# A change to a kernel

A Trainium2 kernel in raw Bass for eight cores. Each change is traced through the code before it is run; then its result is given, and at the end why.

## The inputs

From the reference program:

~~~python
D_MODEL = 1024
BATCH = 8
SEQ = 4096
DEPTH = 1
GLA_HEADS = 4
GLA_DK = 128
GLA_DV = 256
GLA_QK_W = GLA_HEADS * GLA_DK
GLA_V_W = GLA_HEADS * GLA_DV
GATE_RANK = 16
GATE_NORM = 16.0
CHUNK = 64
CONV_W = 1024
CONV_WIDTH = 3
MIX_W = GLA_V_W + CONV_W
SPLITS = [GLA_QK_W, GLA_QK_W, GLA_V_W, GLA_V_W, GATE_RANK, GATE_RANK,
          CONV_W, CONV_W, CONV_W, CONV_W]
IN_W = sum(SPLITS)
EPS = 1e-6
def setup_inputs(seed: int = 0) -> dict:
    key = jax.random.key(seed)
    ks = jax.random.split(key, 14)
    nrm = lambda k_, shp, sc: jax.random.normal(k_, shp, jnp.float32) * sc
    return {
        "x": nrm(ks[0], (BATCH, SEQ, D_MODEL), 1.0),
        "norm_g": 1.0 + nrm(ks[1], (DEPTH, D_MODEL), 0.02),
        "w_in": nrm(ks[2], (DEPTH, D_MODEL, IN_W), D_MODEL ** -0.5),
        "w_gk_f": nrm(ks[3], (DEPTH, GATE_RANK, GLA_QK_W), GATE_RANK ** -0.5),
        "b_gk_f": nrm(ks[4], (DEPTH, GLA_QK_W), 0.1),
        "w_gk_b": nrm(ks[5], (DEPTH, GATE_RANK, GLA_QK_W), GATE_RANK ** -0.5),
        "b_gk_b": nrm(ks[6], (DEPTH, GLA_QK_W), 0.1),
        "gla_norm_g": 1.0 + nrm(ks[7], (DEPTH, GLA_DV), 0.02),
        "conv_w": nrm(ks[8], (DEPTH, CONV_WIDTH, CONV_W), CONV_WIDTH ** -0.5),
        "conv_b": nrm(ks[9], (DEPTH, CONV_W), 0.02),
        "w_out": nrm(ks[10], (DEPTH, MIX_W, D_MODEL), MIX_W ** -0.5),
        "final_g": 1.0 + nrm(ks[11], (D_MODEL,), 0.02),
    }
~~~

## The kernel

This version passes the check below. Parts that the changes do not touch are left out, as marked.

~~~python
import numpy as np
from contextlib import ExitStack
import concourse.bass as bass
import concourse.mybir as mybir
from concourse.bass_utils import run_bass_kernel_spmd
F32 = mybir.dt.float32
BF16 = mybir.dt.bfloat16
I16 = mybir.dt.int16
AF = mybir.ActivationFunctionType
ALU = mybir.AluOpType
D = 1024
KC = 8
NH = 4
IN_W = 7200
EPS = 1e-6
# ... lines 16 to 46 stand in the diff
        fills[bank] += 1
        fill_no[key] = (bank, fills[bank])
    def first_part(h, n):
        lo, hi = 4 * U_END[h], 4 * U_END[h + 1]
# ... lines 51 to 53 left out
    for t in range(NT):
# ... lines 55 to 62 stand in the diff
                number(6, ("Y", h * 16 - 2))
                number(6, ("Y", h * 16 - 1))
            if j < NG:
                r = h * NG + j
                number(0, ("gkf", r))
# ... lines 68 to 93 left out
        for half in range(2):
            number(2 * (t % 2) + half, ("out", 2 * t + half))
    with ExitStack() as st:
        def sb(name, shape, dt, stack=st, side=None):
            return stack.enter_context(nc.sbuf_tensor(name, shape, dt, side=side))
        def sem(name):
            return st.enter_context(nc.semaphore(name))
        ps = st.enter_context(nc.psum_tensor("ps", [128, 8, 512], F32))
        psh = ps.bitcast(BF16)
# ... lines 103 to 113 stand in the diff
        stat = sb("stat", [128, 64], F32, side="right")
        stat_t = sb("stat_t", [128, 16], F32, side="right")
        Dall = sb("Dall", [128, 2, NT], F32, side="right")
        junk_o = sb("junk_o", [128, 256], BF16, side="right")
        T = [sb("T%d" % i, [128, 256], F32, side="right") for i in range(2)]
        with ExitStack() as p1:
            gexp = sb("gexp", [128, KC, 128], F32, p1, "right")
            junk_x = sb("junk_x", [128, D], BF16, p1, "right")
            xt = [sb("xt%d" % i, [128, D], F32, p1, "right") for i in range(6)]
            xn = [sb("xn%d" % i, [128, D], BF16, p1, "right") for i in range(4)]
# ... lines 124 to 129 left out
        with ExitStack() as p4:
# ... lines 131 to 133 left out
            wo = sb("wo", [128, 16, D], BF16, p4)
            r4 = [sb("r4_%d" % i, [128, D], F32, p4) for i in range(3)]
# ... lines 136 to 145 stand in the diff
        t2r = [sb("t2r%d" % i, [128, 4, 256], F32) for i in range(2)]
# ... lines 147 to 155 left out
        with ExitStack() as pf:
            hcs = [sb("hcs%d" % i, [128, 512], F32, pf) for i in range(2)]
            u = [sb("u%d" % i, [128, 514], F32, pf) for i in range(3)]
            sgz = [sb("sgz%d" % i, [128, 512], F32, pf) for i in range(3)]
            t1 = [sb("t1_%d" % i, [128, 512], F32, pf) for i in range(2)]
            yc = [sb("yc%d" % i, [128, 512], BF16, pf) for i in range(2)]
            sf = [sb("sf%d" % i, [128, 256], BF16, pf) for i in range(4)]
# ... lines 163 to 169 stand in the diff
        free_s = [sem("bank%d_evacuated" % b) for b in range(8)]
# ... lines 171 to 179 stand in the diff
        s_sp, s_cum, s_E, s_Ei, s_D = sem("sp_done"), sem("cum_done"), sem("E_done"), sem("Ei_done"), sem("Dall_done")
        s_v, s_sg, s_att = sem("v_done"), sem("sg_steps"), sem("att_f_copied")
        s_To, s_sbs, s_sf = sem("odd_bwd_state_done"), sem("sbs_done"), sem("sf_done")
# ... lines 183 to 190 stand in the diff
        s_fin = sem("final_done")
        s_out = [sem("out_stored%d" % i) for i in range(3)]
        def full(key):
            bank, no = fill_no[key]
            return full_s[bank], no
# ... lines 196 to 204 stand in the diff
        def tile_cols(t):
# ... lines 206 to 209 left out
        def group_of(r):
            return NG - 1 - r % NG
        with nc.Block() as block:
            @block.tensor
            def _(e):
                def before(key):
                    bank, no = fill_no[key]
                    if no > 1:
                        e.wait_ge(free_s[bank], no - 1)
# ... lines 219 to 233 stand in the diff
                    b = before(("lr", g))
                    if g == 0:
                        e.wait_ge(s_wlr, 16)
                    e.wait_ge(*free(("x", 4 * g + 2)))
                    e.wait_ge(*free(("x", 4 * g + 3)))
                    for k in range(KC):
                        ins = e.matmul(ps[0:32, b, :], lhsT=wlr[:, k, :], rhs=hT[:, g, k, :], start=(k == 0), stop=(k == KC - 1))
                    ins.then_inc(full_s[b], 1)
# ... lines 242 to 257 stand in the diff
                    def gates(r):
                        tok = slice(group_of(r) * 512, (group_of(r) + 1) * 512)
                        if r == 0:
                            e.wait_ge(s_wg, 32)
                            e.wait_ge(*free(("lr", NG - 1)))
                        b = before(("gkf", r))
                        e.matmul(ps[:, b, :], lhsT=wg[:, 0, hc], rhs=lrT[:, tok], start=True, stop=True).then_inc(full_s[b], 1)
                        b = before(("gkb", r))
                        e.matmul(ps[:, b, :], lhsT=wg[:, 1, hc], rhs=lrT[:, tok], start=True, stop=True).then_inc(full_s[b], 1)
# ... lines 267 to 287 stand in the diff
                                e.wait_ge(*free(("S", h * NT - 2)))
                        for j in range(2):
# ... lines 290 to 296 stand in the diff
                        e.wait_ge(*free(("k", r)))
                        for j in range(4):
                            e.transpose(psh[:, b, j * 128:(j + 1) * 128], kb[:, j * 128:(j + 1) * 128], ident[:])
                        for j in range(4):
                            ins = e.transpose(psh[:, b, 512 + j * 128:512 + (j + 1) * 128], kf[:, j * 128:(j + 1) * 128], ident[:])
                        ins.then_inc(full_s[b], 1)
                    def scores(which, r):
                        b = before((which, r))
                        e.wait_ge(*free(("q", r)))
                        for j in range(2):
# ... lines 307 to 310 left out
                            ins = e.matmul(ps[:, b, 256 + j * 128:256 + (j + 1) * 128], lhsT=kb[:, tt * 128:(tt + 1) * 128],
# ... lines 312 to 397 left out
                def out_mm(t, half, cs):
                    g, tt = t // 4, t % 4
                    key = ("out", 2 * t + half)
                    if cs[0] == 8:
                        before(key)
                    if cs[0] == 8 and tt == 0 and half == 0:
# ... lines 404 to 413 stand in the diff
                            lhsT = yt[g % 2][:, c, tt * 128:(tt + 1) * 128]
                        ins = e.matmul(ps[:, b, :], lhsT=lhsT, rhs=wo[:, wo_at(c), half * 512:(half + 1) * 512],
                                       start=(c == 8), stop=(c == 7))
                    if cs[-1] == 7:
                        ins.then_inc(full_s[b], 1)
# ... lines 419 to 444 left out
            def _(e):
# ... lines 446 to 452 left out
                def conv_part(p):
                    i, part = divmod(p, 4)
                    if part == 0:
                        e.wait_ge(*full(("conv", p)))
                        if i >= 2:
                            e.wait_ge(*free(("conv", 4 * (i - 2) + 1)))
                        e.activation(out=hcs[i % 2][:], in_=ps[:, CONV_BANK[0], :], func=AF.Copy).then_inc(free_s[CONV_BANK[0]], 1)
                    elif part == 2:
# ... lines 461 to 486 stand in the diff
                    h = r // NG
                    e.wait_ge(*full(("gkf", r)))
                    if r % NG == 0:
                        e.wait_ge(*free(("conv", 4 * (U_END[h] - 1) + 1)))
# ... lines 491 to 529 left out
                for h in range(NH):
# ... lines 531 to 549 left out
                    if h < NH - 1:
                        e.wait_ge(*free(("k", r)))
                        e.wait_ge(s_D, 2 * (r + 1))
                        for n in range(NT):
                            if n:
# ... lines 555 to 560 stand in the diff
                    ss, lnv, rstd = tile_cols(t)
                    e.activation(out=junk_r[:], in_=r4[t % 3][:], func=AF.Square, accum_out=ss).then_inc(s_tss, 1)
                    e.wait_ge(s_tss, t + 1)
                    e.activation(out=lnv, in_=ss, func=AF.Ln, bias=EPS, scale=1.0 / D).then_inc(s_tln, 1)
# ... lines 565 to 580 left out
            def _(e):
                def conv_part(p):
                    i, part = divmod(p, 4)
                    b = CONV_BANK[part]
                    s = sgz[i % 3]
                    if part:
# ... lines 587 to 592 stand in the diff
                        e.tensor_tensor(out=s[:], in0=ps[:, b, :], in1=s[:], op=ALU.mult).then_inc(free_s[b], 1)
# ... lines 594 to 628 stand in the diff
                    if r % NG == 0:
                        e.wait_ge(s_tc, U_END[r // NG])
# ... lines 631 to 784 left out
                def final(t):
                    e.wait_ge(s_trstd, t + 1)
                    if t == 0:
                        e.wait_ge(s_fg, 16)
                    r = r4[t % 3]
                    e.scalar_tensor_tensor(out=r[:], in0=r[:], scalar=tile_cols(t)[2], in1=fg[:],
                                           op0=ALU.mult, op1=ALU.mult).then_inc(s_fin, 1)
# ... lines 792 to 797 stand in the diff
                resid(1, 0)
# ... lines 799 to 814 left out
            def _(e):
# ... lines 816 to 818 left out
                                pattern=[[-1, 128]], channel_multiplier=1).then_inc(s_cst, 1)
# ... lines 820 to 840 stand in the diff
                e.memset(rm[:, 0:512:128], 0.0).then_inc(s_cst, 1)
# ... lines 842 to 844 left out
                e.dma_start(out=wg[0:16, 0, :], in_=w_gk_f_d).then_inc(s_wg, 16)
# ... lines 846 to 892 stand in the diff
                    e.tensor_copy(out=Dall[:, 0, 4 * g:4 * g + 4], in_=E[:, 0, 127:512:128]).then_inc(s_D, 1)
                    e.tensor_copy(out=Dall[:, 1, 4 * g:4 * g + 4], in_=E[:, 1, 0:512:128]).then_inc(s_D, 1)
                def bwd_casts(which, r):
                    g = group_of(r)
# ... lines 897 to 907 left out
                def fwd_cast(h, n):
                    i = h * NT + n
                    e.wait_ge(*free(("S", i)))
                    if n >= 3:
                        e.wait_ge(*full(("O", i - 3)))
                    e.tensor_scalar(out=sf[(n + 1) % 4][:], in0=T[n % 2][:], scalar1=Dall[:, 0, n:n + 1], scalar2=None,
                                    op0=ALU.mult).then_inc(s_sf, 1)
# ... lines 915 to 927 stand in the diff
                    for r in range(r0 + 1, r0 + NG):
                        j = r - r0
                        decay_ends(r)
# ... lines 931 to 938 stand in the diff
                    bwd_casts("S_hi", r)
                    if h < NH - 1:
# ... lines 941 to 954 stand in the diff
                    e.dma_start(out=out_d[t * 128:(t + 1) * 128, :], in_=r4[t % 3][:]).then_inc(s_out[t % 3], 16)
# ... lines 956 to 970 left out
# ... lines 971 to 1001 stand in the diff
                    e.wait_ge(*free(("vz_hi", r)))
                    e.wait_ge(*free(("vz_lo", r)))
# ... lines 1004 to 1009 left out
                def store_y(m):
                    h, g = m // 16, m % 16 // 2
# ... lines 1012 to 1024 stand in the diff
                            e.wait_ge(s_ycst[i], 8 * UNITS)
                            e.wait_ge(s_yst[i], 8 * (NH - 1) * NG)
                    if g < 2:
                        e.wait_ge(*full(("vz_lo", NH * NG - 3 + 2 * g)))
# ... lines 1029 to 1033 left out
                def load_x4(t):
                    if t >= 3:
                        for half in range(2):
                            e.wait_ge(*free(("out", 2 * (t - 3) + half)))
                    e.dma_start(out=x4[t % 3][:], in_=x_d[t * 128:(t + 1) * 128, :]).then_inc(s_x4[t % 3], 16)
                for h in range(NH):
# ... lines 1040 to 1051 stand in the diff
                                load_t2(h, n // 4 + 1)
                            for p in range(first_part(h, n - 1), first_part(h, n)):
# ... lines 1054 to 1063 stand in the diff
                    load_x4(t)
# ... lines 1065 to 1079 left out
def kernel(x, norm_g, w_in, w_gk_f, b_gk_f, w_gk_b, b_gk_b, gla_norm_g, conv_w, conv_b, w_out, final_g):
    x = np.asarray(x, dtype=np.float32)
    B, S, _ = x.shape
    if S not in _NC_CACHE:
# ... lines 1084 to 1093 stand in the diff
        m = dict(shared)
        m["x"] = np.ascontiguousarray(x[b])
# ... lines 1096 to 1098 left out
~~~

## The check

Each version is built for the chip and then run in the instruction-level simulator with its race detector on. The run must end, and the outputs must be finite and agree with the reference within bounds. A version can fail by a data race, a semaphore race, a deadlock, NaN or inf, wrong values, a read of memory that it has not written, or a refusal by the build. The simulator fills memory that was never written with NaN and refuses most reads of bytes that still belong to an earlier tile. The race detector takes semaphore waits and drains, with what follows from them, as order. Queue order serves between TensorE's matmuls and transposes, except in the row-tile case below; on another engine it does not order a compute instruction's write after an earlier compute instruction's read, whatever the distance. It also counts as data races, when nothing orders them, two engines on one PSUM bank and 32-partition quadrant, reads included; two matmuls from different row tiles of one tiling mode into one bank and quadrant; and two Pool instructions in which different Q7 cores both read or both write the same 16 partitions, the cores being counted from each operand's start partition. A wait on an engine's compute instruction covers its earlier compute instructions. Most reads of SBUF or PSUM bytes last written under another tensor's name are refused, padding included.

## Change 1, to the kernel above

~~~diff
--- before.py
+++ after.py
@@ -16,31 +16,53 @@
 OQ, OK_, OV, OZA, OLR, OB, OC, OH, OZC = 0, 512, 1024, 2048, 3072, 3104, 4128, 5152, 6176
 QSCALE = 128.0 ** -0.5
 CONV_OFF = (OH, OC, OZC, OB)
+NCOL = 50
 CONV_BANK = (2, 3, 0, 1)
+SCALE_AT = (18, 19, 21, 22, 24, 25, 27, 28)
 def build(S=4096):
     NT = S // 128
     NG = S // 512
     UNITS = KC * NG
-    U_END = (NG, 3 * NG, 5 * NG, 8 * NG)
+    U_END = (2 * NG, 4 * NG, 6 * NG, 8 * NG)
     nc = bass.Bass("TRN2", target_bir_lowering=False, dynamic_dma_scratch_size=8192)
     x_d = nc.dram_tensor("x", [S, D], F32, kind="ExternalInput").ap()
-    norm_g_d = nc.dram_tensor("norm_g", [D], F32, kind="ExternalInput").ap()
-    w_in_d = nc.dram_tensor("w_in", [D, IN_W], F32, kind="ExternalInput").ap()
+    cols_d = nc.dram_tensor("cols", [128, NCOL], F32, kind="ExternalInput").ap()
+    w_cv_d = nc.dram_tensor("w_cv", [KC, 128, 4 * KC * 128], F32, kind="ExternalInput").ap()
+    w_hd_d = nc.dram_tensor("w_hd", [NH, 128, KC * 768], F32, kind="ExternalInput").ap()
+    w_lr_d = nc.dram_tensor("w_lr", [128, KC * 32], F32, kind="ExternalInput").ap()
     w_gk_f_d = nc.dram_tensor("w_gk_f", [16, 512], F32, kind="ExternalInput").ap()
-    b_gk_f_d = nc.dram_tensor("b_gk_f", [512], F32, kind="ExternalInput").ap()
     w_gk_b_d = nc.dram_tensor("w_gk_b", [16, 512], F32, kind="ExternalInput").ap()
-    b_gk_b_d = nc.dram_tensor("b_gk_b", [512], F32, kind="ExternalInput").ap()
-    gng_d = nc.dram_tensor("gla_norm_g", [256], F32, kind="ExternalInput").ap()
-    conv_w_d = nc.dram_tensor("conv_w", [3, D], F32, kind="ExternalInput").ap()
-    conv_b_d = nc.dram_tensor("conv_b", [D], F32, kind="ExternalInput").ap()
     w_out_d = nc.dram_tensor("w_out", [2048, D], F32, kind="ExternalInput").ap()
     final_g_d = nc.dram_tensor("final_g", [D], F32, kind="ExternalInput").ap()
     out_d = nc.dram_tensor("out", [S, D], F32, kind="ExternalOutput").ap()
     yT_d = nc.dram_tensor("yT_scratch", [16, 128, S], BF16, kind="Internal").ap()
+    wos_d = nc.dram_tensor("wos_scratch", [128, 8, D], BF16, kind="Internal").ap()
     t2_d = nc.dram_tensor("t2_scratch", [NH, NG, 128, 1024], F32, kind="Internal").ap()
-    w_in_v = w_in_d.rearrange("(k p) c -> p k c", p=128)
     w_out_v = w_out_d.rearrange("(c p) d -> p c d", p=128)
     yT_v = yT_d.rearrange("c p s -> p c s")
+    def unit_at(i):
+        if i < 2 * NG:
+            return i % 2, i // 2
+        return i // NG, i % NG
+    def unit_of(c, g):
+        return 2 * g + c if c < 2 else c * NG + g
+    def unit_before(i):
+        return i - (2 if i < 2 * NG else 1)
+    def summed_with(i):
+        g = unit_at(i)[1]
+        return ([unit_before(i)] if g else []) + ([i] if g == NG - 1 else [])
+    sum_order = [j for i in range(UNITS) for j in summed_with(i)]
+    sum_no = {j: k for k, j in enumerate(sum_order)}
+    halo_no, halos = {}, 0
+    for i in range(UNITS):
+        g = unit_at(i)[1]
+        halos += 1
+        if g:
+            halos += 1
+            halo_no[unit_before(i)] = halos
+        if g == NG - 1:
+            halos += 1
+            halo_no[i] = halos
     fill_no = {}
     fills = [0] * 8
     def number(bank, key):
@@ -55,8 +77,8 @@
         number(4 + t % 2, ("x", t))
     for g in range(NG):
         number(6, ("lr", g))
-        for part in range(4):
-            number(CONV_BANK[part], ("conv", 4 * g + part))
+    for p in range(4 * U_END[0]):
+        number(CONV_BANK[p % 4], ("conv", p))
     for h in range(NH):
         for j in range(NG + 1):
             if j == 0 and h:
@@ -103,11 +125,10 @@
         ident = sb("ident", [128, 128], BF16, side="right")
         pmask = sb("pmask", [128, 2, 128], BF16, side="right")
         rm = sb("rm", [128, 512], F32, side="right")
-        gcol = sb("gcol", [128, KC], F32, side="right")
-        gngc = sb("gngc", [128, 2], F32, side="right")
+        cols = sb("pcols", [128, NCOL], F32, side="right")
+        gcol, gngc, bgk = cols[:, 0:8], cols[:, 8:10], cols[:, 10:18]
+        cw, cb = cols[:, 18:42], cols[:, 42:50]
         nbias = sb("nbias", [128, 8], F32, side="right")
-        cw = sb("cw", [128, 3, KC], F32, side="right")
-        cb = sb("cb", [128, KC], F32, side="right")
         wg = sb("wg", [32, 2, 512], BF16, side="right")
         lrT = sb("lrT", [32, S], BF16, side="right")
         wlr = sb("wlr", [128, KC, 32], BF16, side="right")
@@ -136,10 +157,8 @@
             fg = sb("fg", [128, D], F32, p4)
             x4 = [sb("x4_%d" % i, [128, D], F32, p4) for i in range(3)]
         hT = sb("hT", [128, NG, KC, 512], BF16)
-        wc = [sb("wc%d" % i, [128, KC, 4, 128], BF16) for i in range(2)]
-        wq = sb("wq", [128, KC, 128], BF16)
-        wk = sb("wk", [128, KC, 128], BF16)
-        wvz = sb("wvz", [128, KC, 512], BF16)
+        wc = [sb("wc%d" % i, [128, 4, KC, 128], BF16) for i in range(2)]
+        whd = sb("whd", [128, KC, 768], BF16)
         with ExitStack() as p5:
             junk_r = sb("junk_r", [128, D], BF16, p5)
         ystg = [sb("ystg%d" % i, [128, 2, 512], BF16) for i in range(2)]
@@ -163,7 +182,7 @@
             ytok = [sb("ytok%d" % i, [128, 256], BF16, pf) for i in range(4)]
         with ExitStack() as py:
             y3 = sb("y3", [128, 2, S], BF16, py)
-        wst = [r4[0], r4[1], r4[2], fg]
+        wob = r4[1].bitcast(BF16)
         def wo_at(c):
             return (4, 0, 12, 8)[c // 4] + c % 4
         full_s = [sem("bank%d_filled" % b) for b in range(8)]
@@ -171,9 +190,10 @@
         s_cst, s_ld, s_wg, s_wlr = sem("const_set"), sem("const_loaded"), sem("wg_loaded"), sem("wlr_loaded")
         s_nb, s_gexp = sem("nbias_done"), sem("gexp_done")
         s_x = [sem("x_loaded%d" % i) for i in range(6)]
-        s_ss, s_ln, s_rstd, s_xn = sem("sumsq_done"), sem("ln_done"), sem("rstd_done"), sem("xn_done")
-        s_wc = [[sem("wc%d_%d_loaded" % (i, j)) for j in range(4)] for i in range(2)]
-        s_wq, s_wk, s_wvz = sem("wq_loaded"), sem("wk_loaded"), sem("wvz_loaded")
+        s_ss, s_ln, s_rstd = sem("sumsq_done"), sem("ln_done"), sem("rstd_done")
+        s_xa, s_xd = sem("xn_left_done"), sem("xn_right_done")
+        s_wc = [sem("wc%d_loaded" % i) for i in range(2)]
+        s_whd = sem("whd_loaded")
         s_sgz, s_halo = sem("sgz_steps"), sem("halo_done")
         s_ta, s_tb, s_tc, s_yc = sem("tap1_done"), sem("tap0_done"), sem("tap2_done"), sem("yc_done")
         s_ycst = [sem("yc_stored%d" % i) for i in range(2)]
@@ -183,8 +203,9 @@
         s_t2st = [sem("t2_stored%d" % i) for i in range(2)]
         s_t2ld = [sem("t2_loaded%d" % i) for i in range(2)]
         s_yst = [sem("ystg_stored%d" % i) for i in range(2)]
-        s_wst = [sem("w_out_staged%d" % i) for i in range(4)]
-        s_wos, s_wol, s_fg = sem("w_out_scaled"), [sem("w_out_loaded%d" % i) for i in range(2)], sem("fg_loaded")
+        s_wst, s_wos, s_fg = sem("w_out_staged"), sem("w_out_scaled"), sem("fg_loaded")
+        s_wost = [sem("w_out_kept%d" % i) for i in range(2)]
+        s_wol = [sem("w_out_loaded%d" % i) for i in range(4)]
         s_yt = [sem("yt_loaded%d" % i) for i in range(2)]
         s_x4 = [sem("x4_loaded%d" % i) for i in range(3)]
         s_tss, s_tln, s_trstd = sem("tile_sumsq_done"), sem("tile_ln_done"), sem("tile_rstd_done")
@@ -196,9 +217,6 @@
         def free(key):
             bank, no = fill_no[key]
             return free_s[bank], no
-        def halos_of(i):
-            c, g = divmod(i, NG)
-            return 16 * c + (2 * g + 3 if g < NG - 1 else 16)
         def stat_cols(i):
             o = 4 * (i % 16)
             return stat[:, o:o + 1], stat[:, o + 1:o + 2], stat[:, o + 2:o + 3]
@@ -219,15 +237,15 @@
                     return bank
                 def conv_part(p):
                     i, part = divmod(p, 4)
-                    c, g = divmod(i, NG)
+                    c, g = unit_at(i)
                     b = before(("conv", p))
-                    if g == 0:
-                        e.wait_ge(s_wc[c % 2][part], 16 * (c // 2 + 1))
+                    if g == 0 and part == 0:
+                        e.wait_ge(s_wc[c % 2], 16 * (c // 2 + 1))
                     if c == 0 and part == 0:
                         e.wait_ge(*free(("x", 4 * g + 2)))
                         e.wait_ge(*free(("x", 4 * g + 3)))
                     for k in range(KC):
-                        ins = e.matmul(ps[:, b, :], lhsT=wc[c % 2][:, k, part, :], rhs=hT[:, g, k, :],
+                        ins = e.matmul(ps[:, b, :], lhsT=wc[c % 2][:, part, k, :], rhs=hT[:, g, k, :],
                                        start=(k == 0), stop=(k == KC - 1))
                     ins.then_inc(full_s[b], 1)
                 def lowrank(g):
@@ -242,16 +260,18 @@
                 e.wait_ge(s_cst, 2)
                 for t in range(NT):
                     b = before(("x", t))
-                    e.wait_ge(s_xn, t + 1)
+                    e.wait_ge(s_xa, t + 1)
+                    e.wait_ge(s_xd, t + 1)
                     for c in range(KC):
                         ins = e.transpose(psh[:, b, c * 128:(c + 1) * 128], xn[t % 4][:, c * 128:(c + 1) * 128], ident[:])
                     ins.then_inc(full_s[b], 1)
                     if t >= 4:
                         if t % 4 == 0:
                             lowrank(t // 4 - 1)
-                        conv_part(t - 4)
+                        conv_part(2 * (t - 4))
+                        conv_part(2 * (t - 4) + 1)
                 lowrank(NG - 1)
-                for p in range(4 * NG - 4, 4 * NG):
+                for p in range(2 * (NT - 4), 2 * NT):
                     conv_part(p)
                 for h in range(NH):
                     hc = slice(h * 128, (h + 1) * 128)
@@ -267,21 +287,18 @@
                     def q_proj(r):
                         b = before(("q", r))
                         if r % NG == 0:
-                            e.wait_ge(s_wq, 16 * (h + 1))
+                            e.wait_ge(s_whd, 16 * (h + 1))
                         for k in range(KC):
-                            ins = e.matmul(ps[:, b, :], lhsT=wq[:, k, :], rhs=hT[:, group_of(r), k, :], start=(k == 0), stop=(k == KC - 1))
+                            ins = e.matmul(ps[:, b, :], lhsT=whd[:, k, 0:128], rhs=hT[:, group_of(r), k, :], start=(k == 0), stop=(k == KC - 1))
                         ins.then_inc(full_s[b], 1)
                     def k_proj(r):
                         b = before(("k", r))
-                        if r % NG == 0:
-                            e.wait_ge(s_wk, 16 * (h + 1))
                         for k in range(KC):
-                            ins = e.matmul(ps[:, b, :], lhsT=wk[:, k, :], rhs=hT[:, group_of(r), k, :], start=(k == 0), stop=(k == KC - 1))
+                            ins = e.matmul(ps[:, b, :], lhsT=whd[:, k, 128:256], rhs=hT[:, group_of(r), k, :], start=(k == 0), stop=(k == KC - 1))
                         ins.then_inc(full_s[b], 1)
                     def vz_proj(which, r):
                         b = before((which, r))
                         if r % NG == 0:
-                            e.wait_ge(s_wvz, 32 * (h + 1))
                             if which == "vz_hi":
                                 e.wait_ge(*free(("O", h * NT - 1) if h else ("x", NT - 1)))
                             elif h:
@@ -290,7 +307,7 @@
                             tt = (2 if which == "vz_hi" else 0) + j
                             for k in range(KC):
                                 ins = e.matmul(ps[:, b + j, :], lhsT=hT[:, group_of(r), k, tt * 128:(tt + 1) * 128],
-                                               rhs=wvz[:, k, :], start=(k == 0), stop=(k == KC - 1))
+                                               rhs=whd[:, k, 256:768], start=(k == 0), stop=(k == KC - 1))
                         ins.then_inc(full_s[b], 1)
                     def key_transposes(r):
                         b = before(("T", r))
@@ -404,10 +421,8 @@
                         e.wait_ge(s_yt[g % 2], 64 * (g // 2 + 1))
                     b = fill_no[key][0]
                     for c in cs:
-                        if t == 0 and half == 0 and c in (8, 12):
-                            e.wait_ge(s_wol[(c - 8) // 4], 16)
-                        if t == 0 and half == 0 and c == 0:
-                            e.wait_ge(s_wos, 8)
+                        if t == 0 and half == 0 and c % 4 == 0:
+                            e.wait_ge(s_wol[c // 4], 16)
                         if c in (6, 7):
                             lhsT = y3[:, c - 6, t * 128:(t + 1) * 128]
                         else:
@@ -461,26 +476,31 @@
                         s = sgz[i % 3]
                         e.wait_ge(*full(("conv", p)))
                         if i >= 3:
-                            e.wait_ge(s_yc, i - 2)
+                            e.wait_ge(s_yc, sum_no[i - 3] + 1)
                         e.activation(out=s[:], in_=ps[:, CONV_BANK[2], :], func=AF.Exp, scale=-1.0).then_inc(s_sgz, 1)
                         e.wait_ge(s_sgz, 3 * i + 1)
                         e.activation(out=s[:], in_=s[:], func=AF.Ln, bias=1.0, scale=1.0).then_inc(s_sgz, 1)
                         e.wait_ge(s_sgz, 3 * i + 2)
                         e.activation(out=s[:], in_=s[:], func=AF.Exp, scale=-1.0).then_inc(s_sgz, 1)
+                def lr_evac(g):
+                    e.wait_ge(*full(("lr", g)))
+                    e.activation(out=lrT[:, g * 512:(g + 1) * 512], in_=ps[0:32, 6, :], func=AF.Copy).then_inc(free_s[6], 1)
                 for t in range(NT):
                     e.wait_ge(s_x[t % 6], 16 * (t // 6 + 1))
                     rms_rstd(t, xt[t % 6][:], D, junk_x[:])
+                    if t >= 4:
+                        e.wait_ge(*full(("x", t - 4)))
+                    e.wait_ge(s_rstd, t + 1)
+                    e.activation(out=xn[t % 4][:, 0:512], in_=xt[t % 6][:, 0:512], func=AF.Copy, scale=stat_cols(t)[2]).then_inc(s_xa, 1)
                     if t >= 6:
-                        conv_part(t - 6)
-                    if t >= 6 and t % 4 == 2:
-                        g = t // 4 - 1
-                        e.wait_ge(*full(("lr", g)))
-                        e.activation(out=lrT[:, g * 512:(g + 1) * 512], in_=ps[0:32, 6, :], func=AF.Copy).then_inc(free_s[6], 1)
-                for p in range(NT - 6, NT - 4):
+                        if t % 4 == 2:
+                            lr_evac(t // 4 - 1)
+                        conv_part(2 * (t - 6))
+                        conv_part(2 * (t - 6) + 1)
+                for p in range(2 * (NT - 6), 2 * (NT - 4)):
                     conv_part(p)
-                e.wait_ge(*full(("lr", NG - 1)))
-                e.activation(out=lrT[:, S - 512:S], in_=ps[0:32, 6, :], func=AF.Copy).then_inc(free_s[6], 1)
-                for p in range(NT - 4, NT):
+                lr_evac(NG - 1)
+                for p in range(2 * (NT - 4), 2 * NT):
                     conv_part(p)
                 e.wait_ge(s_nb, 1)
                 def gate_sp(r):
@@ -555,6 +575,13 @@
                                 out_rstd(h * NT + n - 1)
                             for p in range(first_part(h, n), first_part(h, n + 1)):
                                 conv_part(p)
+                            if h == NH - 2 and n in SCALE_AT:
+                                c = SCALE_AT.index(n)
+                                e.wait_ge(s_wst, 16 * (c + 1))
+                                if c >= 2:
+                                    e.wait_ge(s_wost[c % 2], 16 * (c // 2))
+                                e.activation(out=wob[:, (c % 2) * D:(c % 2 + 1) * D], in_=r4[0][:], func=AF.Copy,
+                                             scale=gngc[:, c % 2:c % 2 + 1]).then_inc(s_wos, 1)
                 def tile_rstd(t):
                     for half in range(2):
                         e.wait_ge(*free(("out", 2 * t + half)))
@@ -587,6 +614,8 @@
                         e.wait_ge(*full(("conv", p)))
                     if part == 1:
                         e.wait_ge(*free(("conv", p - 1)))
+                        if i >= 3:
+                            e.wait_ge(s_tc, sum_no[i - 3] + 1)
                         e.tensor_tensor(out=u[i % 3][:, 1:513], in0=ps[:, b, :], in1=hcs[i % 2][:], op=ALU.mult).then_inc(free_s[b], 1)
                     elif part == 2:
                         e.wait_ge(s_sgz, 3 * i + 3)
@@ -594,35 +623,43 @@
                     elif part == 3:
                         e.wait_ge(*free(("conv", p - 1)))
                         e.tensor_tensor(out=s[:], in0=ps[:, b, :], in1=s[:], op=ALU.mult).then_inc(free_s[b], 1)
-                        if i % NG:
-                            conv_taps(i - 1)
-                        if i % NG == NG - 1:
-                            conv_taps(i)
+                        for j in summed_with(i):
+                            conv_taps(j)
                 def conv_taps(i):
-                    c = i // NG
-                    w, t = u[i % 3], t1[i % 2]
-                    e.wait_ge(s_ta, i + 1)
-                    e.wait_ge(s_halo, halos_of(i))
-                    e.scalar_tensor_tensor(out=t[:], in0=w[:, 0:512], scalar=cw[:, 0, c:c + 1], in1=t[:],
+                    c, no = unit_at(i)[0], sum_no[i]
+                    w, t = u[i % 3], t1[no % 2]
+                    e.wait_ge(s_ta, no + 1)
+                    e.wait_ge(s_halo, halo_no[i])
+                    e.scalar_tensor_tensor(out=t[:], in0=w[:, 0:512], scalar=cw[:, c:c + 1], in1=t[:],
                                            op0=ALU.mult, op1=ALU.add).then_inc(s_tb, 1)
-                    e.wait_ge(s_tb, i + 1)
-                    e.scalar_tensor_tensor(out=t[:], in0=w[:, 2:514], scalar=cw[:, 2, c:c + 1], in1=t[:],
+                    e.wait_ge(s_tb, no + 1)
+                    e.scalar_tensor_tensor(out=t[:], in0=w[:, 2:514], scalar=cw[:, 16 + c:17 + c], in1=t[:],
                                            op0=ALU.mult, op1=ALU.add).then_inc(s_tc, 1)
-                e.wait_ge(s_ld, 96)
-                e.tensor_scalar(out=nbias[:], in0=nbias[:], scalar1=-1.0, scalar2=None, op0=ALU.mult).then_inc(s_nb, 1)
+                e.wait_ge(s_ld, 16)
+                e.tensor_scalar(out=nbias[:], in0=bgk, scalar1=-1.0, scalar2=None, op0=ALU.mult).then_inc(s_nb, 1)
                 e.wait_ge(s_cst, 4)
                 for c in range(KC):
                     e.tensor_scalar(out=gexp[:, c, :], in0=gexp[:, c, :], scalar1=gcol[:, c:c + 1], scalar2=None,
                                     op0=ALU.mult).then_inc(s_gexp, 1)
                 e.wait_ge(s_gexp, KC)
-                for t in range(NT):
+                def x_evac(t):
                     e.wait_ge(*full(("x", t)))
                     e.tensor_tensor(out=hT[:, t // 4, :, (t % 4) * 128:(t % 4 + 1) * 128],
                                     in0=psh[:, 4 + t % 2, :].rearrange("p (c t) -> p c t", c=KC),
                                     in1=gexp[:], op=ALU.mult).then_inc(free_s[4 + t % 2], 1)
-                    if t >= 5:
-                        conv_part(t - 5)
-                for p in range(NT - 5, NT):
+                for t in range(NT + 2):
+                    if t < NT:
+                        if t >= 4:
+                            e.wait_ge(*full(("x", t - 4)))
+                        e.wait_ge(s_rstd, t + 1)
+                        e.tensor_scalar(out=xn[t % 4][:, 512:1024], in0=xt[t % 6][:, 512:1024], scalar1=stat_cols(t)[2], scalar2=None,
+                                        op0=ALU.mult).then_inc(s_xd, 1)
+                    if t >= 2:
+                        x_evac(t - 2)
+                    if t >= 6:
+                        conv_part(2 * (t - 6))
+                        conv_part(2 * (t - 6) + 1)
+                for p in range(2 * (NT - 4), 2 * NT):
                     conv_part(p)
                 def scans(r):
                     e.wait_ge(s_sp, r + 1)
@@ -792,6 +829,8 @@
                 for n in range(5):
                     slot(n)
                 e.wait_ge(s_wos, 8)
+                for i in range(2):
+                    e.wait_ge(s_wost[i], 64)
                 resid(0, 0)
                 resid(0, 1)
                 slot(5)
@@ -820,21 +859,18 @@
                 e.memset(wg[:], 0.0).then_inc(s_cst, 1)
                 e.memset(gexp[:], 1.0).then_inc(s_cst, 1)
                 e.wait_ge(s_cst, 4)
-                e.dma_start(out=wlr[:], in_=w_in_v[:, :, OLR:OLR + 32]).then_inc(s_wlr, 16)
+                e.dma_start(out=wlr[:].rearrange("p k r -> p (k r)"), in_=w_lr_d).then_inc(s_wlr, 16)
                 def load_wc(c):
-                    for part, off in enumerate(CONV_OFF):
-                        if c >= 2:
-                            e.wait_ge(*full(("conv", 4 * ((c - 1) * NG - 1) + part)))
-                        e.dma_start(out=wc[c % 2][:, :, part, :], in_=w_in_v[:, :, off + c * 128:off + (c + 1) * 128]
-                                    ).then_inc(s_wc[c % 2][part], 16)
-                def load_qkvz(h):
+                    if c >= 2:
+                        for part in range(4):
+                            e.wait_ge(*full(("conv", 4 * unit_of(c - 2, NG - 1) + part)))
+                    e.dma_start(out=wc[c % 2][:].rearrange("p a k c -> p (a k c)"), in_=w_cv_d[c]).then_inc(s_wc[c % 2], 16)
+                def load_whd(h):
                     if h:
                         e.wait_ge(*full(("vz_lo", h * NG - 1)))
-                    e.dma_start(out=wq[:], in_=w_in_v[:, :, OQ + h * 128:OQ + (h + 1) * 128]).then_inc(s_wq, 16)
-                    e.dma_start(out=wk[:], in_=w_in_v[:, :, OK_ + h * 128:OK_ + (h + 1) * 128]).then_inc(s_wk, 16)
-                    e.dma_start(out=wvz[:, :, 0:256], in_=w_in_v[:, :, OV + h * 256:OV + (h + 1) * 256]).then_inc(s_wvz, 16)
-                    e.dma_start(out=wvz[:, :, 256:512], in_=w_in_v[:, :, OZA + h * 256:OZA + (h + 1) * 256]).then_inc(s_wvz, 16)
+                    e.dma_start(out=whd[:].rearrange("p k c -> p (k c)"), in_=w_hd_d[h]).then_inc(s_whd, 16)
                 load_wc(0)
+                load_wc(1)
                 e.memset(rm[:], 1.0).then_inc(s_cst, 1)
                 e.memset(pmask[:], 1.0).then_inc(s_cst, 1)
                 e.wait_ge(s_cst, 6)
@@ -846,47 +882,40 @@
                 e.dma_start(out=wg[16:32, 1, :], in_=w_gk_b_d).then_inc(s_wg, 16)
                 def conv_part(p):
                     i, part = divmod(p, 4)
-                    c, g = divmod(i, NG)
+                    c, g = unit_at(i)
                     if part == 1:
                         e.wait_ge(*free(("conv", p)))
                         w = u[i % 3]
                         if g:
-                            prev = u[(i - 1) % 3]
+                            prev = u[unit_before(i) % 3]
                             e.tensor_copy(out=w[:, 0:1], in_=prev[:, 512:513]).then_inc(s_halo, 1)
                             e.tensor_copy(out=prev[:, 513:514], in_=w[:, 1:2]).then_inc(s_halo, 1)
                         else:
                             e.memset(w[:, 0:1], 0.0).then_inc(s_halo, 1)
                         if g == NG - 1:
                             e.memset(w[:, 513:514], 0.0).then_inc(s_halo, 1)
-                        if i >= 2:
-                            e.wait_ge(s_yc, i - 1)
-                        e.tensor_scalar(out=t1[i % 2][:], in0=w[:, 1:513], scalar1=cw[:, 1, c:c + 1], scalar2=cb[:, c:c + 1],
-                                        op0=ALU.mult, op1=ALU.add).then_inc(s_ta, 1)
+                        for j in summed_with(i):
+                            no = sum_no[j]
+                            if no >= 2:
+                                e.wait_ge(s_yc, no - 1)
+                            e.tensor_scalar(out=t1[no % 2][:], in0=u[j % 3][:, 1:513], scalar1=cw[:, 8 + c:9 + c],
+                                            scalar2=cb[:, c:c + 1], op0=ALU.mult, op1=ALU.add).then_inc(s_ta, 1)
                     elif part == 3:
-                        if g:
-                            conv_end(i - 1)
-                        if g == NG - 1:
-                            conv_end(i)
+                        for j in summed_with(i):
+                            conv_end(j)
                 def conv_end(i):
-                    e.wait_ge(s_tc, i + 1)
-                    if i >= 2:
-                        e.wait_ge(s_ycst[i % 2], 16 * (i // 2))
-                    e.tensor_tensor(out=yc[i % 2][:], in0=t1[i % 2][:], in1=sgz[i % 3][:], op=ALU.mult).then_inc(s_yc, 1)
-                e.wait_ge(s_ld, 96)
-                for t in range(NT):
-                    e.wait_ge(s_rstd, t + 1)
-                    if t >= 4:
-                        e.wait_ge(*full(("x", t - 4)))
-                    e.tensor_scalar(out=xn[t % 4][:], in0=xt[t % 6][:], scalar1=stat_cols(t)[2], scalar2=None,
-                                    op0=ALU.mult).then_inc(s_xn, 1)
-                    if t == 2:
-                        load_qkvz(0)
-                    if t == 6:
-                        load_wc(1)
-                    if t >= 6:
-                        conv_part(t - 6)
-                for p in range(NT - 6, NT):
+                    no = sum_no[i]
+                    e.wait_ge(s_tc, no + 1)
+                    if no >= 2:
+                        e.wait_ge(s_ycst[no % 2], 16 * (no // 2))
+                    e.tensor_tensor(out=yc[no % 2][:], in0=t1[no % 2][:], in1=sgz[i % 3][:], op=ALU.mult).then_inc(s_yc, 1)
+                e.wait_ge(s_ld, 16)
+                for p in range(4 * U_END[0]):
+                    if p == 24:
+                        load_whd(0)
                     conv_part(p)
+                load_wc(2)
+                load_wc(3)
                 def decay_ends(r):
                     g = group_of(r)
                     e.wait_ge(s_E, r + 1)
@@ -915,13 +944,7 @@
                 def load_wo(j):
                     e.wait_ge(*full(("vz_lo", (NH - 1) * NG + j)))
                     c = 8 + 4 * j
-                    e.dma_start(out=wo[:, wo_at(c):wo_at(c) + 4, :], in_=w_out_v[:, c:c + 4, :]).then_inc(s_wol[j], 16)
-                def scale_wo(j):
-                    e.wait_ge(*full(("vz_lo", (NH - 1) * NG + 2 + j)))
-                    for c in range(4 * j, 4 * j + 4):
-                        e.wait_ge(s_wst[c % 4], 16 * (j + 1))
-                        e.tensor_scalar(out=wo[:, wo_at(c), :], in0=wst[c % 4][:], scalar1=gngc[:, c % 2:c % 2 + 1], scalar2=None,
-                                        op0=ALU.mult).then_inc(s_wos, 1)
+                    e.dma_start(out=wo[:, wo_at(c):wo_at(c) + 4, :], in_=w_out_v[:, c:c + 4, :]).then_inc(s_wol[2 + j], 16)
                 for h in range(NH):
                     r0 = h * NG
                     decay_ends(r0)
@@ -931,8 +954,6 @@
                         if h == NH - 1:
                             if j in (1, 2):
                                 load_wo(j - 1)
-                            if j in (3, 4):
-                                scale_wo(j - 3)
                         bwd_casts("S_hi", r - 1)
                         bwd_casts("S_lo", r - 1)
                     r = r0 + NG - 1
@@ -941,14 +962,14 @@
                         conv_part(4 * U_END[h] + 1)
                     bwd_casts("S_lo", r)
                     if h < NH - 1:
-                        load_qkvz(h + 1)
+                        load_whd(h + 1)
                         for n in range(NT):
                             if n < NT - 1:
                                 fwd_cast(h, n)
                             for p in range(first_part(h, n), first_part(h, n + 1)):
                                 conv_part(p)
                                 c = p // (4 * NG)
-                                if p % (4 * NG) == 6 and c + 1 < KC:
+                                if p % (4 * NG) == 6 and 4 <= c + 1 < KC:
                                     load_wc(c + 1)
                 def store_out(t):
                     e.wait_ge(s_fin, t + 1)
@@ -971,31 +992,28 @@
             def _(e):
                 def load_x(t):
                     if t >= 6:
-                        e.wait_ge(s_xn, t - 5)
+                        e.wait_ge(s_xa, t - 5)
+                        e.wait_ge(s_xd, t - 5)
                     e.dma_start(out=xt[t % 6][:], in_=x_d[t * 128:(t + 1) * 128, :]).then_inc(s_x[t % 6], 16)
-                for t in range(3):
+                for t in range(2):
                     load_x(t)
-                e.dma_start(out=gcol[:], in_=norm_g_d.rearrange("(c p) -> p c", p=128), allow_slow_non_contiguous=True).then_inc(s_ld, 16)
-                e.dma_start(out=gngc[:], in_=gng_d.rearrange("(j p) -> p j", p=128), allow_slow_non_contiguous=True).then_inc(s_ld, 16)
-                e.dma_start(out=nbias[:, 0:4], in_=b_gk_f_d.rearrange("(h p) -> p h", p=128), allow_slow_non_contiguous=True).then_inc(s_ld, 16)
-                e.dma_start(out=nbias[:, 4:8], in_=b_gk_b_d.rearrange("(h p) -> p h", p=128), allow_slow_non_contiguous=True).then_inc(s_ld, 16)
-                e.dma_start(out=cw[:], in_=conv_w_d.rearrange("k (c p) -> p k c", p=128), allow_slow_non_contiguous=True).then_inc(s_ld, 16)
-                e.dma_start(out=cb[:], in_=conv_b_d.rearrange("(c p) -> p c", p=128), allow_slow_non_contiguous=True).then_inc(s_ld, 16)
+                e.dma_start(out=cols[:], in_=cols_d).then_inc(s_ld, 16)
                 def store_yc(i):
-                    c, g = divmod(i, NG)
-                    e.wait_ge(s_yc, i + 1)
-                    e.dma_start(out=yT_v[:, 8 + c, g * 512:(g + 1) * 512], in_=yc[i % 2][:]).then_inc(s_ycst[i % 2], 16)
+                    c, g = unit_at(i)
+                    no = sum_no[i]
+                    e.wait_ge(s_yc, no + 1)
+                    e.dma_start(out=yT_v[:, 8 + c, g * 512:(g + 1) * 512], in_=yc[no % 2][:]).then_inc(s_ycst[no % 2], 16)
                 def store_after(p):
                     i, part = divmod(p, 4)
-                    if part == 3 and i % NG:
-                        store_yc(i - 1)
-                    if part == 3 and i % NG == NG - 1:
-                        store_yc(i)
-                for t in range(3, NT):
+                    if part == 3:
+                        for j in summed_with(i):
+                            store_yc(j)
+                for t in range(2, NT):
                     load_x(t)
                     if t >= 8:
-                        store_after(t - 8)
-                for p in range(NT - 8, NT):
+                        store_after(2 * (t - 8))
+                        store_after(2 * (t - 8) + 1)
+                for p in range(2 * (NT - 8), 2 * NT):
                     store_after(p)
                 def store_t2(r):
                     h, g = r // NG, group_of(r)
@@ -1012,13 +1030,21 @@
                     i = h * NG + g
                     e.wait_ge(*free(("Y", m)))
                     e.dma_start(out=yT_v[:, 2 * h:2 * h + 2, g * 512:(g + 1) * 512], in_=ystg[i % 2][:]).then_inc(s_yst[i % 2], 16)
-                def stage_w_out(j):
-                    for i in range(4):
-                        if j:
-                            e.wait_ge(s_wos, i + 1)
-                        else:
-                            e.wait_ge(*full(("conv", 4 * UNITS - 4 + i)))
-                        e.dma_start(out=wst[i][:], in_=w_out_v[:, 4 * j + i, :]).then_inc(s_wst[i], 16)
+                def stage_w_out(c):
+                    if c == 0:
+                        for part in range(4):
+                            e.wait_ge(*full(("conv", 4 * unit_of(KC - 2, NG - 1) + part)))
+                    else:
+                        e.wait_ge(s_wos, c)
+                    e.dma_start(out=r4[0][:], in_=w_out_v[:, c, :]).then_inc(s_wst, 16)
+                def keep_w_out(c):
+                    e.wait_ge(s_wos, c + 1)
+                    e.dma_start(out=wos_d[:, c, :], in_=wob[:, (c % 2) * D:(c % 2 + 1) * D]).then_inc(s_wost[c % 2], 16)
+                def load_wo(j):
+                    e.wait_ge(*full(("vz_lo", (NH - 1) * NG + 2 + j)))
+                    for i in range(2):
+                        e.wait_ge(s_wost[i], 64)
+                    e.dma_start(out=wo[:, wo_at(4 * j):wo_at(4 * j) + 4, :], in_=wos_d[:, 4 * j:4 * j + 4, :]).then_inc(s_wol[j], 16)
                 def load_yt(g):
                     if g == 0:
                         for i in range(2):
@@ -1040,12 +1066,10 @@
                     r0 = h * NG
                     if h:
                         store_y(16 * h - 1)
-                    if h == NH - 1:
-                        stage_w_out(0)
                     for r in range(r0, r0 + NG - 2):
                         store_t2(r)
-                        if h == NH - 1 and r == r0 + 3:
-                            stage_w_out(1)
+                        if h == NH - 1 and r - r0 in (3, 4):
+                            load_wo(r - r0 - 3)
                     if h < NH - 1:
                         for n in range(NT):
                             if n % 4 == 0 and 4 <= n < NT - 4:
@@ -1054,10 +1078,17 @@
                                 store_after(p)
                             if n % 4 == 2 and n >= 6:
                                 store_y(16 * h + (n - 4) // 2)
+                            if h == NH - 2:
+                                if n == SCALE_AT[0] - 1:
+                                    stage_w_out(0)
+                                if n in SCALE_AT:
+                                    c = SCALE_AT.index(n)
+                                    keep_w_out(c)
+                                    if c + 1 < 8:
+                                        stage_w_out(c + 1)
                         for p in range(first_part(h, NT - 1), first_part(h, NT)):
                             store_after(p)
                 load_yt(0)
-                e.wait_ge(s_wos, 8)
                 e.dma_start(out=fg[:], in_=final_g_d.partition_broadcast(128)).then_inc(s_fg, 16)
                 load_yt(1)
                 for t in range(3):
@@ -1084,10 +1115,18 @@
         _NC_CACHE[S] = build(S)
     nc = _NC_CACHE[S]
     f = lambda a: np.ascontiguousarray(np.asarray(a, dtype=np.float32))
+    w = f(w_in)[0]
+    blk = lambda o, n: w[:, o:o + n].reshape(KC, 128, n)
+    w_cv = np.stack([np.stack([blk(o + c * 128, 128) for o in CONV_OFF]) for c in range(KC)])
+    w_hd = np.stack([np.concatenate([blk(OQ + h * 128, 128), blk(OK_ + h * 128, 128), blk(OV + h * 256, 256),
+                                     blk(OZA + h * 256, 256)], axis=2) for h in range(NH)])
+    col = lambda a: f(a).reshape(-1, 128).T
     shared = {
-        "norm_g": f(norm_g)[0], "w_in": f(w_in)[0], "w_gk_f": f(w_gk_f)[0], "b_gk_f": f(b_gk_f)[0],
-        "w_gk_b": f(w_gk_b)[0], "b_gk_b": f(b_gk_b)[0], "gla_norm_g": f(gla_norm_g)[0],
-        "conv_w": f(conv_w)[0], "conv_b": f(conv_b)[0], "w_out": f(w_out)[0], "final_g": f(final_g),
+        "cols": f(np.concatenate([col(norm_g), col(gla_norm_g), col(b_gk_f), col(b_gk_b), col(conv_w), col(conv_b)], axis=1)),
+        "w_cv": f(w_cv.transpose(0, 3, 1, 2, 4)).reshape(KC, 128, -1),
+        "w_hd": f(w_hd.transpose(0, 2, 1, 3)).reshape(NH, 128, -1),
+        "w_lr": f(blk(OLR, 32).transpose(1, 0, 2)).reshape(128, -1),
+        "w_gk_f": f(w_gk_f)[0], "w_gk_b": f(w_gk_b)[0], "w_out": f(w_out)[0], "final_g": f(final_g),
     }
     in_maps = []
     for b in range(B):
~~~

### Trace

1. The hunks in order.
 - Setup: `U_END` becomes (16,32,48,64) at NG=8. New packed DRAM inputs and `wos_scratch`. Tables `unit_at`, `sum_no`, `halo_no`.
 - `fill_no`: 64 conv parts numbered in phase 1.
 - SBUF: `cols` replaces the small columns, `wc` is reordered, `whd` replaces `wq/wk/wvz`, `wob` is a bitcast of `r4[1]`.
 - Semaphores: `s_xa/s_xd`, `s_wc` per buffer, `s_whd`, `s_wst`, `s_wost`, four `s_wol`.
 - PE: two conv parts per tile, `whd` slices, `s_wol` waits.
 - ACT: left half of `xn`, conv parts, `w_out` scaling in head 2.
 - DVE: right half of `xn`, `x_evac` two tiles late, reordered taps.
 - Pool: bigger loads, conv only. SP: one `cols` load, staging, keeping and loading of `w_out`.
 - Host: packing.

2. Packing. `blk` gives (k,p,col). `w_cv` is (c,part,k,p,col), and `transpose(0,3,1,2,4)` gives (c,p,part,k,col), which is `p (a k c)`. `w_hd` becomes (h,p,k,768), with q 0:128, k 128:256, v and z 256:768, as PE slices it. The columns are 8+2+4+4+24+8=50. The conv tap index is tap*8+c, matching `cw[:, c]`, `8+c` and `16+c`. The casting loads sit on Pool, as the Trainium skill's DMA engine page requires; the `cols`, `wos` and staging DMAs on SP keep their dtype. No value error here.

3. Sum order. Units 0..15 alternate c=0,1. Unit 2 sums 0, unit 3 sums 1, unit 13 sums 11, unit 14 sums 12 and 14, unit 15 sums 13 and 15, unit 17 sums 16. Thus `sum_no[14]`=13 and `sum_no[13]`=14. Are three `u` slots enough with a predecessor two units back? Unit 5 writes `u[2]`, holding unit 2; unit 2 was summed at unit 4 part 3, and DVE waits `s_tc >= sum_no[2]+1`=3. Unit 16 reuses `u[1]` of unit 13 and waits 15, reached in unit 15. That wait implies Pool's tap-1 read (`s_ta`) and halo copies (`s_halo`). The slots hold.

4. Halo counts. Pool gives 1 increment at g=0, 2 afterwards, 1 more at g=7; the table counts the same. For unit 14 `halo_no[12]` is its second increment and `halo_no[14]` its third. Halo writes touch columns 0 and 513 only, while tap 1 reads 1:513.

5. `t1`, `sgz`, `yc`. Pool at unit 14 needs `s_yc` 11 then 12; unit 13 ended with 12. Unit 15 needs 13 and 14; unit 14 leaves 14. ACT rewrites `sgz[16%3]` after `s_yc` 15, which Pool reaches in unit 15. `yc[no%2]` waits `16*(no//2)` and SP stores in the same order, so each store semaphore ends at 512, the `8*UNITS` of the kept wait.

6. Does phase 1 lock up? PE at t issues parts 2(t-4), +1 and needs 2(t-6), +1 evacuated, which ACT and DVE do in iteration t; those were filled at PE t-2. PE at t=4 waits for `x` 3, evacuated at DVE t=5, which needs only `s_rstd` 6 and transposes 3. At t=20, part 32 (unit 8, g=4) waits for `x` 19, evacuated at DVE t=21 before its conv parts. The tails: ACT 52..55, `lr_evac(7)`, 56..63; DVE through t=33 ends at 55, then 56..63; PE lowrank(7) needs `x` 31 from DVE t=33. SP's `store_after(2(t-8))` concerns a DVE iteration t-2, already supplied with x tiles. No cycle.

7. `xn`, `xt`, `stat`. Both halves wait `full(("x", t-4))`; PE waits both counters; reload of `xt` waits both. A `stat` column returns at t+16, after an x load that followed `s_xd`. Does leaving Pool out unorder the reuse of p1 bytes? ACT's first gate waits for DVE's evacuation of part 61, after every `x_evac` and right half; the left halves lie before it through PE and DVE. Ordered.

8. `wc` loads. `load_wc(2)` waits unit 14's parts, `load_wc(3)` unit 15's; `load_wc(4)` comes at p=102 and waits unit 23 (parts 92..95). PE waits 16*(c//2+1) with one DMA per load. Good.

9. `whd`: only `q_proj` waits `s_whd`. If vz or k ran first in a head, it would race; the call order is in left-out lines. Key transposes and scores need q and k products, and nothing printed puts vz first. The reload waits `vz_lo` of the last round, a PE completion covering earlier ones.

10. `r4[0]`, `r4[1]` as staging while conv c=7 runs. p4 and `hT` onward start at one place if the lines before `wo` hold two 16 KiB `yt`: 32768+32768 = 65536 = size of `hT`. Then `r4[0..1]` fill exactly 65536..73728, `wc0`, and `r4[2]`, `fg` cover `wc1`; `x4` is 12288 bytes, equal to `whd`. `stage_w_out(0)` waits parts 220..223 of c=6, the last user of `wc0`. Closed, with the `yt` lines unprinted. `fg` lost its `s_wos` wait, but SP has by then waited on head 3 `vz_lo`, after all conv matmuls.

11. Staging ring. Stage c waits `s_wos` c; ACT waits 16*(c+1), and for c≥2 `s_wost[c%2]` 16*(c//2): c=2 16, c=7 48. Keeps total 64 on each semaphore, awaited by `load_wo` and before `resid`. `gngc[:, c%2]` fits 256-wide rows. ACT's `gngc` read follows `s_nb`, which follows `s_ld`.

12. Can ACT and SP block each other? ACT n=19 waits stage 1, issued at SP n=18 after `store_y` of group 3 (tiles 12..15) and conv parts of n=17; ACT is past tile 15's statistics at n=16. ACT n=25 waits stage 5, after SP's n=24 t2 load, which frees on tiles through 23. ACT n=28 needs SP n=27, with no load. Each of ACT's waits on SP reaches back at least one iteration; exact Y and t2 waits are unprinted.

13. `load_wo(0)` on SP: `wo_at(0)`=4 is bytes 40960..49152, `hT` group 5, freed by `vz_lo` round 26; j=1 is group 4, round 27. PE waits `s_wol[c//4]` at c=8,12,0,4.

14. Weighing: no printed line yields a fault. The riskiest access is the `r4[0]` staging write beside the running c=7 conv, closed by the waits on unit 55's parts. What remains is the ACT–SP handshake and the order of q before vz in unprinted lines. The forecast is a pass.

Verdict before the run: it passes the check (chance of passing: 77 in 100).

### Result

The version passed the check. It also gave the right result on a Trainium2 chip.

## Why change 1 passed

A near version failed with a data race:

~~~text
RaceCondition: Single-core race (core 0)
WRITE(u0) without proper synchronization with prior op READ(u0) which is DVE instruction #42, but this WRITE is only synchronized with DVE instructions through #41.
Prior Instruction I-11220 : DVE TensorScalarPtr out=[dt.float32@t1_0_set:[[512, 128], [1, 512]]] in=[dt.float32@u0_set+2:[[514, 128], [1, 512]], dt.float32@pcols_set+34:[[50, 128], [1, 1]], dt.float32@t1_0_set:[[512, 128], [1, 512]]] op0=AluOpType.mult reverse0=False op1=AluOpType.add reverse1=False apply_transpose=False is_tensor_scalar_addr=False is_scalar_tensor_tensor=True is_tensor_tensor_scan=False negate_second_output=False  update:S[tap2_done]++1
[cut]
~~~

From that version to this one:

~~~diff
--- before.py
+++ after.py
@@ -615,4 +615,6 @@
                     if part == 1:
                         e.wait_ge(*free(("conv", p - 1)))
+                        if i >= 3:
+                            e.wait_ge(s_tc, sum_no[i - 3] + 1)
                         e.tensor_tensor(out=u[i % 3][:, 1:513], in0=ps[:, b, :], in1=hcs[i % 2][:], op=ALU.mult).then_inc(free_s[b], 1)
                     elif part == 2:
~~~

The riskiest spot is the reuse of the three `u` buffers by DVE. Unit 3 writes `u[0]`, which unit 0 filled. With two channel blocks interleaved, unit 0 is summed in unit 2 part 3, so its tap-2 read, `in0=w[:, 2:514]`, comes only shortly before unit 3's `out=u[i % 3][:, 1:513]` on the same engine.

The check's stated rule decides it: outside TensorE, queue order does not order a compute instruction's write after an earlier compute instruction's read. The added `e.wait_ge(s_tc, sum_no[i - 3] + 1)` waits for 1 here, which is exactly that read's increment. At unit 16 it waits for 15.

The near version lacks only this wait. Its message names a READ of `u0` with `u0_set+2`, `pcols_set+34` (18+16+0, tap 2 of c=0) and `tap2_done`. Counted through the printed DVE code, instruction #42 is unit 0's tap 2. The message prints no id for the write, but in the code the next write of `u[0]` over the columns that this tap reads is unit 3's product.

The kernel before the change had no such line and needed none. There unit 0 was summed in unit 1, and in unit 2 DVE's taps waited `s_halo` at 5. Pool reached that halo copy only after `conv_end(0)` had waited for `s_tc` 1. Now the halo count awaited for unit 0 is 4, reached before `conv_end(0)`.

The near version on a chip: not run.

The trace in hindsight. The forecast was right. Step 3 met the deciding point, although step 14 called the `r4[0]` staging the riskiest access: it ran the three `u` slots by hand and named the `s_tc` wait, with 3 at unit 5 and 15 at unit 16, both correct on recount. It took unit 5 rather than unit 3, the first reuse, and did not say that the hazard is DVE against its own earlier read. Step 9 rested on the unprinted call order of `q_proj` and `vz_proj`, step 10 on the unprinted `yt` lines, and step 12 on unprinted Y and t2 waits. The pass shows that none of the three brought a fault in the simulator, and the right chip result agrees with it.

To carry over. When a change reorders the units that share a ring of buffers, recheck each slot's rewrite against the same engine's last read of it, since the old order may have been carried by another engine's semaphore that now arrives too early.
